# A change to a kernel

A Trainium2 kernel in Tile. Each change is traced through the code before it is run; then its result is given, and at the end why.

## The inputs

From the reference program:

~~~python
D_MODEL = 1024
BATCH = 1
SEQ = 512
DEPTH = 1
CHUNK = 64
QUERY_BLOCK = 128
HEAD_DIM = 64
SB_HEADS = 8
RW_HEADS = 8
BRANCH_WIDTH = 512
N_BRANCHES = 2
DECAY_LORA = 64
ICLR_LORA = 64
GATE_LORA = 160
D_FF = 2816
CONV_WIDTH = 3
NORM_EPS = 1e-6
GN_EPS = 64e-5
SB_COLS = 3 * BRANCH_WIDTH
RW_COLS = 3 * BRANCH_WIDTH + DECAY_LORA + ICLR_LORA + GATE_LORA
GATE_COLS = N_BRANCHES * D_MODEL
IN_COLS = SB_COLS + RW_COLS + GATE_COLS
kernel_name = "stickbreak_rwkv7_gated_hybrid"
_drawn_inputs = setup_inputs
def setup_inputs(seed: int = 0) -> dict:
    key = jax.random.key(seed)
    ks = jax.random.split(key, 26)
    L = DEPTH
    def nrm(k, shape, scale):
        return scale * jax.random.normal(k, shape, jnp.float32)
    def gain(k, shape):
        return 1.0 + 0.02 * jax.random.normal(k, shape, jnp.float32)
    return {
        "x": jax.random.normal(ks[0], (BATCH, SEQ, D_MODEL), jnp.float32),
        "attn_norm_g": gain(ks[1], (L, D_MODEL)),
        "w_in": nrm(ks[2], (L, D_MODEL, IN_COLS), D_MODEL ** -0.5),
        "q_norm_g": gain(ks[3], (L, HEAD_DIM)),
        "k_norm_g": gain(ks[4], (L, HEAD_DIM)),
        "rwkv_shift_mu": jax.random.uniform(ks[5], (L, RW_COLS), jnp.float32),
        "decay_base": jax.random.uniform(ks[6], (L, BRANCH_WIDTH), jnp.float32, minval=-6.0, maxval=1.0),
        "decay_up": nrm(ks[7], (L, DECAY_LORA, BRANCH_WIDTH), 0.5 * DECAY_LORA ** -0.5),
        "iclr_base": jax.random.uniform(ks[8], (L, BRANCH_WIDTH), jnp.float32, minval=-1.0, maxval=1.0),
        "iclr_up": nrm(ks[9], (L, ICLR_LORA, BRANCH_WIDTH), 0.5 * ICLR_LORA ** -0.5),
        "out_gate_up": nrm(ks[10], (L, GATE_LORA, BRANCH_WIDTH), GATE_LORA ** -0.5),
        "key_k": 0.85 + 0.02 * jax.random.normal(ks[11], (L, BRANCH_WIDTH), jnp.float32),
        "key_a": gain(ks[12], (L, BRANCH_WIDTH)),
        "bonus_rk": nrm(ks[13], (L, RW_HEADS, HEAD_DIM), 0.1),
        "group_norm_w": gain(ks[14], (L, BRANCH_WIDTH)),
        "group_norm_b": nrm(ks[15], (L, BRANCH_WIDTH), 0.02),
        "branch_gate_b": nrm(ks[16], (L, N_BRANCHES, D_MODEL), 0.02),
        "w_branch": nrm(ks[17], (L, N_BRANCHES, BRANCH_WIDTH, D_MODEL), BRANCH_WIDTH ** -0.5),
        "w_out": nrm(ks[18], (L, D_MODEL, D_MODEL), D_MODEL ** -0.5),
        "ffn_norm_g": gain(ks[19], (L, D_MODEL)),
        "w_ffn_up": nrm(ks[20], (L, D_MODEL, 2 * D_FF), D_MODEL ** -0.5),
        "ffn_conv_w": nrm(ks[21], (L, CONV_WIDTH, 2 * D_FF), CONV_WIDTH ** -0.5),
        "ffn_conv_b": nrm(ks[22], (L, 2 * D_FF), 0.02),
        "w_ffn_down": nrm(ks[23], (L, D_FF, D_MODEL), D_FF ** -0.5),
    }
def setup_inputs(seed=0):
    import zlib
    import numpy as np
    out = dict(_drawn_inputs(seed))
    spreads = {}
    factors = {'attn_norm_g': 3.549,
     'q_norm_g': 200.0,
     'k_norm_g': 200.0,
     'decay_up': 7.688,
     'key_k': 200.0,
     'key_a': 8.0,
     'group_norm_w': 185.15,
     'group_norm_b': 191.933,
     'branch_gate_b': 8.0,
     'ffn_norm_g': 21.847,
     'ffn_conv_b': 22.493}
    for name, (base, spread) in spreads.items():
        noise = np.random.default_rng([zlib.crc32(name.encode()), seed]).standard_normal(out[name].shape)
        drawn = base * np.exp(spread * noise) if base else spread * noise
        out[name] = __import__('jax').numpy.asarray(drawn.astype(out[name].dtype))
    for name, factor in factors.items():
        out[name] = (out[name] * factor).astype(out[name].dtype)
    return out
~~~

## The kernel

This version passes the check below.

~~~python
import math
from contextlib import ExitStack
import concourse.bass as bass
import concourse.tile as tile
from concourse import mybir
from concourse._compat import with_exitstack
F32 = mybir.dt.float32
F32R = mybir.dt.float32r
BF16 = mybir.dt.bfloat16
AF = mybir.ActivationFunctionType
ALU = mybir.AluOpType
PSUM = bass.MemoryType.PSUM
DRAM = bass.MemoryType.DRAM
P = 128
D = 1024
T = 512
KT = D // P
BW = 512
DFF = 2816
NFF = DFF // P
SBC = 3 * BW
RWC = 3 * BW + 64 + 64 + 160
GOFF = SBC + RWC
CH = 64
NC = T // CH
GAM = math.exp(-0.5)
NORM_EPS = 1e-6
GN_EPS = 64e-5
NEG = -1.0e30
_SPEC = [("ag", 8), ("fg", 8), ("mu", 15), ("db", 4), ("ib", 4), ("keyk", 4), ("keya", 4), ("rk", 4),
         ("gw", 4), ("gb", 4), ("bg", 16), ("cw0", 44), ("cw1", 44), ("cw2", 44), ("cb", 44),
         ("qg", 1), ("kg", 1)]
VOFF = {}
_o = 0
for _n, _w in _SPEC:
    VOFF[_n] = _o
    _o += _w
NVEC = _o
_ORDER = mybir.DependencyInfo(mybir.DependencyClass.NoSync, mybir.DependencyReason.DATA)
SET_LE = "natural_log_exp_and_others"
SET_SG = "sigmoid_and_others"
SET_SI = "silu_and_others"
@with_exitstack
def hybrid_block(ctx: ExitStack, tc: tile.TileContext, xT, w_in, vecs, decay_up, iclr_up, out_gate_up,
                 w_branch, w_out, w_up, w_down, out):
    nc = tc.nc
    V, A, G, PE = nc.vector, nc.scalar, nc.gpsimd, nc.tensor
    state = {"load": None, "members": [], "funcs": ()}
    def load_set(name, funcs):
        ld = A.preload_act_table_set(name)
        for m in state["members"]:
            tc.add_manual_dep(ld.ins, m.name, _ORDER, reason="table set order")
        state["load"], state["members"], state["funcs"] = ld, [], funcs
    def act(o, i, func, **kw):
        ins = A.activation(o, i, func, **kw)
        if func in (AF.Exp, AF.Ln, AF.Sigmoid, AF.Tanh, AF.Silu):
            assert func in state["funcs"], func
            tc.add_manual_dep(ins.ins, state["load"].ins.name, _ORDER, reason="table set order")
            state["members"].append(ins.ins)
        return ins
    def f(ap):
        return ap.bitcast(F32)
    cpool = ctx.enter_context(tc.tile_pool(name="const", bufs=1))
    keep = ctx.enter_context(tc.tile_pool(name="keep", bufs=1))
    wpool = ctx.enter_context(tc.tile_pool(name="w", bufs=2))
    dram = ctx.enter_context(tc.tile_pool(name="dram", bufs=2, space=DRAM))
    psd = ctx.enter_context(tc.tile_pool(name="psd", bufs=2, space=PSUM))
    vec = cpool.tile([P, NVEC], F32, name="vec")
    A.dma_start(vec, vecs)
    ident = cpool.tile([P, P], F32, name="ident")
    ones = cpool.tile([P, P], F32, name="ones")
    bo = cpool.tile([P, P], F32, name="bo")
    cen = cpool.tile([P, P], F32, name="cen")
    id2 = cpool.tile([P, CH], F32, name="id2")
    maskq = cpool.tile([P, P], F32, name="maskq")
    ntri = cpool.tile([P, P], F32R, name="ntri")
    none_ = cpool.tile([P, P], F32R, name="none")
    idb = cpool.tile([P, P], BF16, name="idb")
    mskb = cpool.tile([P, P], BF16, name="mskb")
    rst = cpool.tile([P, T], F32, name="rst")
    eps_n = cpool.tile([P, 1], F32, name="eps_n")
    eps_g = cpool.tile([P, 1], F32, name="eps_g")
    tmpc = keep.tile([P, P], F32, tag="rs2", name="tmpc")
    V.memset(ones, 1.0)
    V.memset(eps_n, NORM_EPS)
    V.memset(eps_g, GN_EPS)
    G.memset(ident, 0.0)
    G.affine_select(out=ident, in_=ident, compare_op=ALU.not_equal, fill=1.0, base=0,
                    pattern=[[-1, P]], channel_multiplier=1)
    V.memset(bo, 0.0)
    V.memset(bo[0:64, 0:64], 1.0)
    V.memset(bo[64:128, 64:128], 1.0)
    V.scalar_tensor_tensor(cen, bo, -1.0 / 64.0, ident, op0=ALU.mult, op1=ALU.add)
    V.tensor_copy(id2[0:64], ident[0:64, 0:64])
    V.tensor_copy(id2[64:128], ident[64:128, 64:128])
    V.memset(maskq, 1.0)
    for half in range(2):
        rows = slice(64 * half, 64 * half + 64)
        G.affine_select(out=maskq[rows, 0:64], in_=maskq[rows, 0:64], compare_op=ALU.is_ge, fill=0.0,
                        base=0, pattern=[[1, 64]], channel_multiplier=-1)
        G.affine_select(out=maskq[rows, 64:128], in_=maskq[rows, 64:128], compare_op=ALU.is_gt, fill=0.0,
                        base=0, pattern=[[1, 64]], channel_multiplier=-1)
    V.memset(tmpc, -1.0)
    V.tensor_copy(none_, tmpc)
    G.affine_select(out=tmpc, in_=tmpc, compare_op=ALU.is_ge, fill=0.0, base=0,
                    pattern=[[-1, P]], channel_multiplier=1)
    V.tensor_copy(ntri, tmpc)
    V.tensor_copy(idb, ident)
    mz = keep.tile([P, P], F32, tag="rs2", name="mz")
    V.memset(mz, 0.0)
    G.affine_select(out=mz, in_=mz, compare_op=ALU.is_gt, fill=NEG, base=0,
                    pattern=[[1, P]], channel_multiplier=-1)
    V.tensor_copy(mskb, mz)
    V.memset(rst, 1.0)
    V.memset(rst.rearrange("p (c t) -> p c t", t=CH)[:, :, CH - 1 : CH], 0.0)
    def vcol(n, i=0, w=1):
        return vec[:, VOFF[n] + i : VOFF[n] + i + w]
    mu1 = cpool.tile([P, 15], F32, name="mu1")
    V.tensor_scalar(mu1, vcol("mu", 0, 15), -1.0, 1.0, op0=ALU.mult, op1=ALU.add)
    ndb = cpool.tile([P, 8], F32, name="ndb")
    V.tensor_scalar(ndb, vcol("db", 0, 8), -1.0, None, op0=ALU.mult)
    ka1 = cpool.tile([P, 4], F32, name="ka1")
    V.tensor_scalar(ka1, vcol("keya", 0, 4), -1.0, 1.0, op0=ALU.mult, op1=ALU.add)
    qg8 = cpool.tile([P, 1], F32, name="qg8")
    V.tensor_scalar(qg8, vcol("qg"), 0.125, None, op0=ALU.mult)
    lup = cpool.tile([P, BW], F32, name="lup")
    ogu0 = cpool.tile([P, BW], F32, name="ogu0")
    ogu1 = cpool.tile([32, BW], F32, name="ogu1")
    A.dma_start(lup[0:64], decay_up)
    A.dma_start(lup[64:128], iclr_up)
    A.dma_start(ogu0, out_gate_up[0:128])
    A.dma_start(ogu1, out_gate_up[128:160])
    def load_w(src, nk):
        raw = wpool.tile([P, KT, P], F32, tag="wraw", name="wraw")
        nc.sync.dma_start(raw[:, 0:nk], src.rearrange("(k p) c -> p k c", p=P))
        hi = wpool.tile([P, KT, P], F32R, tag="whi", name="whi")
        lo = wpool.tile([P, KT, P], F32R, tag="wlo", name="wlo")
        A.copy(hi[:, 0:nk], raw[:, 0:nk])
        V.tensor_tensor(lo[:, 0:nk], raw[:, 0:nk], f(hi[:, 0:nk]), op=ALU.subtract)
        return hi, lo
    def split(hi, lo, src):
        A.copy(hi, src)
        V.tensor_tensor(lo, src, f(hi), op=ALU.subtract)
    def mm3(ps, w, acts, first=True, last=True):
        hi, lo = w
        n = len(acts)
        for k, (ah, al) in enumerate(acts):
            PE.matmul(ps, hi[:, k, :], ah, start=(first and k == 0), stop=False)
            PE.matmul(ps, hi[:, k, :], al, start=False, stop=False)
            PE.matmul(ps, lo[:, k, :], ah, start=False, stop=(last and k == n - 1))
    def bank(pool=None, tag="pd"):
        return (pool or psd).tile([P, T], F32, tag=tag, name=tag)
    hhi = keep.tile([P, KT, T], F32R, tag="hhi", name="hhi")
    hlo = keep.tile([P, KT, T], F32R, tag="hlo", name="hlo")
    load_set(SET_LE, (AF.Exp, AF.Ln))
    def inv_rms_bcast(rs, tmp, tiles, pool):
        acc = pool.tile([P, T], F32, tag="ssa", name="ssa")
        for k, t_ in enumerate(tiles):
            if k == 0:
                act(acc, t_, AF.Square)
            else:
                sq = pool.tile([P, T], F32, tag="ssq", name="ssq", bufs=2)
                act(sq, t_, AF.Square)
                V.tensor_tensor(acc, acc, sq, op=ALU.add)
        ps = bank()
        PE.matmul(ps, ones, acc, start=True, stop=True)
        act(tmp, ps, AF.Ln, scale=1.0 / D, bias=eps_n)
        act(rs, tmp, AF.Exp, scale=-0.5)
    with tc.tile_pool(name="p0", bufs=1) as p0:
        xt = p0.tile([P, KT, T], F32, name="xt")
        for k in range(0, KT, 2):
            nc.sync.dma_start(xt[:, k : k + 2], xT[k * P : (k + 2) * P].rearrange("(k p) t -> p k t", p=P))
        rs = p0.tile([P, T], F32, name="rs")
        tmp0 = p0.tile([P, T], F32, name="tmp0")
        inv_rms_bcast(rs, tmp0, [xt[:, k] for k in range(KT)], p0)
        for k in range(KT):
            hr = p0.tile([P, T], F32, tag="hr", name="hr", bufs=3)
            V.scalar_tensor_tensor(hr, xt[:, k], vcol("ag", k), rs, op0=ALU.mult, op1=ALU.mult)
            split(hhi[:, k], hlo[:, k], hr)
    h_acts = [(hhi[:, k], hlo[:, k]) for k in range(KT)]
    def project(c0):
        w = load_w(w_in[:, c0 : c0 + P], KT)
        ps = bank()
        mm3(ps, w, h_acts)
        return ps
    def shift_evac(dst, ps, mi, n=P):
        act(dst[0:n], ps[0:n], AF.Identity, scale=mu1[0:n, mi : mi + 1])
        V.scalar_tensor_tensor(dst[0:n, 1:T], ps[0:n, 0 : T - 1], vcol("mu", mi)[0:n], dst[0:n, 1:T],
                               op0=ALU.mult, op1=ALU.add)
    wal = keep.tile([P, T], F32, tag="rs2", name="wal")
    gl0 = cpool.tile([P, T], F32, name="gl0")
    gl1 = cpool.tile([32, T], F32, name="gl1")
    load_set(SET_SG, (AF.Sigmoid, AF.Tanh))
    RW0 = SBC
    ps = project(RW0 + 3 * BW)
    shift_evac(wal, ps, 12)
    act(wal[0:64], wal[0:64], AF.Tanh)
    ps = project(RW0 + 3 * BW + 128)
    shift_evac(gl0, ps, 13)
    act(gl0, gl0, AF.Sigmoid)
    ps = project(RW0 + 3 * BW + 256)
    shift_evac(gl1, ps, 14, 32)
    act(gl1, gl1, AF.Sigmoid)
    load_set(SET_LE, (AF.Exp, AF.Ln))
    o_sb = [keep.tile([P, T], F32, tag=f"o{i}", name=f"o{i}") for i in range(4)]
    o_rw = [keep.tile([P, T], F32, tag=f"o{i + 4}", name=f"o{i + 4}") for i in range(4)]
    ph1 = ExitStack()
    atp = ph1.enter_context(tc.tile_pool(name="at", bufs=1))
    rwp = ph1.enter_context(tc.tile_pool(name="rw", bufs=1))
    psr = ph1.enter_context(tc.tile_pool(name="psr", bufs=3, space=PSUM))
    psz = ph1.enter_context(tc.tile_pool(name="psz", bufs=2, space=PSUM))
    pso = ph1.enter_context(tc.tile_pool(name="pso", bufs=1, space=PSUM))
    TT = rwp.tile([64, 16, 64], F32, name="TT")
    G.memset(TT[32:64, :, 0:32], 0.0)
    def tmp(i):
        return rwp.tile([P, T], F32, tag=f"t{i}", name=f"t{i}")
    def rw_prep(p):
        d = {}
        pk = project(RW0 + BW + p * P)
        k = tmp(0)
        shift_evac(k, pk, 4 + p)
        pr_ = project(RW0 + p * P)
        r = tmp(1)
        shift_evac(r, pr_, p)
        pv = project(RW0 + 2 * BW + p * P)
        ARV = rwp.tile([P, NC, 3, CH], F32, tag="ARV", name="ARV", bufs=2)
        BK = rwp.tile([P, NC, 2, CH], F32, tag="BK", name="BK", bufs=1)
        vv = ARV[:, :, 2, :]
        pvc = pv.rearrange("p (c t) -> p c t", t=CH)
        act(vv, pvc, AF.Identity, scale=mu1[:, 8 + p : 9 + p])
        mv = vcol("mu", 8 + p)
        V.scalar_tensor_tensor(vv[:, :, 1:CH], pvc[:, :, 0 : CH - 1], mv, vv[:, :, 1:CH],
                               op0=ALU.mult, op1=ALU.add)
        V.scalar_tensor_tensor(vv[:, 1:NC, 0:1], pvc[:, 0 : NC - 1, CH - 1 : CH], mv, vv[:, 1:NC, 0:1],
                               op0=ALU.mult, op1=ALU.add)
        sic = rwp.tile([P, 2, T], F32, tag="sic", name="sic")
        for j in range(2):
            pl = bank(psr, "pr")
            PE.matmul(pl, lup[64 * j : 64 * j + 64, p * P : (p + 1) * P], wal[64 * j : 64 * j + 64, :],
                      start=True, stop=True)
            act(sic[:, j], pl, AF.Exp, scale=-1.0, bias=ndb[:, 4 * j + p : 4 * j + p + 1])
        V.tensor_scalar(sic, sic, 1.0, None, op0=ALU.add)
        V.reciprocal(sic, sic)
        s, ic = sic[:, 0], sic[:, 1]
        c = tmp(2)
        V.tensor_tensor_scan(c[:, ::-1], rst[:, ::-1], s[:, ::-1], 0.0, op0=ALU.mult, op1=ALU.add)
        fx = tmp(3)
        V.tensor_tensor(fx, c, s, op=ALU.subtract)
        GC = rwp.tile([P, NC, 1], F32, tag="GC", name="GC", bufs=2)
        act(GC, c.rearrange("p (c t) -> p c t", t=CH)[:, :, 0:1], AF.Exp, scale=-GAM)
        e1 = c
        act(e1, c, AF.Exp, scale=GAM)
        e2 = tmp(4)
        act(e2, fx, AF.Exp, scale=GAM)
        e3 = fx
        act(e3, fx, AF.Exp, scale=-GAM)
        def c3(a):
            return a.rearrange("p (c t) -> p c t", t=CH)
        sq = tmp(5)
        act(sq, k, AF.Square, scale=vcol("keyk", p))
        pn = bank(psr, "pr")
        PE.matmul(pn, bo, sq, start=True, stop=True)
        V.tensor_scalar(sq, pn, 1.0e-24, None, op0=ALU.max)
        act(sq, sq, AF.Ln)
        act(sq, sq, AF.Exp, scale=-0.5)
        kk = tmp(6)
        V.scalar_tensor_tensor(kk, k, vcol("keyk", p), sq, op0=ALU.mult, op1=ALU.mult)
        V.scalar_tensor_tensor(ARV[:, :, 1, :], c3(kk), -1.0, c3(e1), op0=ALU.mult, op1=ALU.mult)
        V.tensor_tensor(ARV[:, :, 0, :], c3(r), c3(e2), op=ALU.mult)
        V.tensor_tensor(kk, kk, ic, op=ALU.mult)
        V.tensor_tensor(BK[:, :, 0, :], c3(kk), c3(e3), op=ALU.mult)
        V.tensor_scalar(ic, ic, vcol("keya", p), ka1[:, p : p + 1], op0=ALU.mult, op1=ALU.add)
        V.tensor_tensor(k, k, ic, op=ALU.mult)
        V.tensor_tensor(BK[:, :, 1, :], c3(k), c3(e3), op=ALU.mult)
        rkb = rwp.tile([P, T], F32, tag="rkb", name="rkb", bufs=2)
        V.scalar_tensor_tensor(rkb, r, vcol("rk", p), k, op0=ALU.mult, op1=ALU.mult)
        d.update(ARV=ARV, BK=BK, GC=GC, rkb=rkb)
        return d
    def rw_stage1(d):
        ARV, BK = d["ARV"], d["BK"]
        sc = dram.tile([2, 16, 32, 32], F32, tag="sc", name="sc")
        d["QA"] = []
        for hf in range(2):
            QA = rwp.tile([P, 4, 2, 256], F32, tag="QA", name="QA", bufs=4)
            d["QA"].append(QA)
            for c2 in range(2):
                pp = [bank(psr, "pr"), bank(psr, "pr")]
                for h in range(2):
                    hr = slice(64 * h, 64 * h + 64)
                    for j in range(2):
                        c = 4 * hf + 2 * c2 + j
                        PE.matmul(pp[h][:, j * P : (j + 1) * P], BK[hr, c].rearrange("p s t -> p (s t)"),
                                  ARV[hr, c, 0:2].rearrange("p s t -> p (s t)"), start=True, stop=True)
                    V.tensor_tensor(QA[:, 2 * c2 : 2 * c2 + 2, h, 64:192],
                                    pp[h][:, 0:256].rearrange("p (j n) -> p j n", j=2),
                                    maskq[:, None, :].broadcast_to([P, 2, P]), op=ALU.mult)
                for j in range(2):
                    c = 4 * hf + 2 * c2 + j
                    PE.transpose(pp[j][:, 256:384], BK[:, c].rearrange("p s t -> p (s t)"), ident)
                    PE.transpose(pp[j][:, 384:512], ARV[:, c, 1:3].rearrange("p s t -> p (s t)"), ident)
                    A.copy(QA[:, 2 * c2 + j].rearrange("p h (s n) -> p s h n", s=4)[:, 0:4:3],
                           pp[j][:, 256:512].rearrange("p (s h n) -> p s h n", s=2, h=2))
            for b in range(2):
                nc.sync.dma_start(
                    sc[b, hf * 8 : hf * 8 + 8].rearrange("q i t -> i q t"),
                    QA[32 * b : 32 * b + 32].rearrange("p c h n -> p (c h) n")[:, :, 128 + 32 * b : 160 + 32 * b])
        d["sc"] = sc
    def rw_solve(d):
        E = G
        N = rwp.tile([32, 32, 32], F32, tag="N", name="N")
        nc.sync.dma_start(N, d["sc"].rearrange("b q i t -> (b q) i t"))
        U = rwp.tile([32, 32, 32], F32, tag="U", name="U")
        tm = rwp.tile([32, 256], F32, tag="tm", name="tm")
        E.memset(U, 0.0)
        E.memset(U.rearrange("p i t -> p (i t)")[:, ::33], 1.0)
        for s in range(31):
            n = 31 - s
            tv = tm[:, : (s + 1) * n].rearrange("p (i t) -> p i t", i=s + 1)
            E.tensor_tensor(tv, U[:, 0 : s + 1, s : s + 1].broadcast_to([32, s + 1, n]),
                            N[:, s : s + 1, s + 1 :].broadcast_to([32, s + 1, n]), op=ALU.mult)
            E.tensor_tensor(U[:, 0 : s + 1, s + 1 :], U[:, 0 : s + 1, s + 1 :], tv, op=ALU.add)
        ut = rwp.tile([16, 32, 32], F32, tag="N", name="ut")
        V.tensor_copy(ut, U[0:16].rearrange("p i t -> p t i"))
        su = dram.tile([2, 16, 32, 32], F32, tag="su", name="su")
        st = dram.tile([16, 32, 32], F32, tag="st", name="st")
        nc.sync.dma_start(su.rearrange("b q i t -> (b q) i t"), U)
        nc.sync.dma_start(st, ut)
        d["su"], d["st"] = su, st
    def rw_stage2(d):
        for b in range(2):
            nc.sync.dma_start(TT[32 * b : 32 * b + 32, :, 32 * b : 32 * b + 32],
                              d["su"][b].rearrange("q i t -> i q t"))
        U1 = rwp.tile([64, 16, 32], F32, tag="U1", name="U1")
        nc.sync.dma_start(U1[0:32], d["st"].rearrange("q i t -> i q t"))
        d["U1"] = U1
        QAs, U1, ARV = d["QA"], d["U1"], d["ARV"]
        pa = bank(psr, "pr")
        for q in range(16):
            QA = QAs[q // 8]
            PE.matmul(pa[32:64, q * 32 : q * 32 + 32], QA[0:32, (q % 8) // 2, q % 2, 160:192], U1[0:32, q],
                      start=True, stop=True)
        a1 = U1
        V.tensor_copy(a1[32:64].rearrange("p q n -> p (q n)"), pa[32:64])
        pu = bank(psr, "pr")
        for q in range(16):
            PE.matmul(pu[0:32, q * 32 : q * 32 + 32], a1[32:64, q], TT[32:64, q, 32:64], start=True, stop=True)
        V.tensor_copy(TT[0:32, :, 32:64], pu[0:32].rearrange("p (q n) -> p q n", q=16))
        d["MY"] = []
        for hf in range(2):
            QA = QAs[hf]
            pl = bank(psr, "pr")
            for q in range(8):
                PE.matmul(pl[0:64, q * 64 : q * 64 + 64], QA[64:128, q // 2, q % 2, 128:192],
                          QA[64:128, q // 2, q % 2, 192:256], start=True, stop=True)
            A.copy(QA[0:64].rearrange("p c h n -> p (c h) n")[:, :, 128:192],
                   pl[0:64].rearrange("p (q n) -> p q n", q=8))
            for c2 in range(2):
                px = bank(psr, "pr")
                for q in range(4):
                    ci, h = 2 * c2 + q // 2, q % 2
                    PE.matmul(px[0:64, q * P : (q + 1) * P], TT[:, hf * 8 + c2 * 4 + q],
                              QA[0:64, ci, h, 128:256], start=True, stop=True)
                pxv = px[0:64].rearrange("p (q n) -> p q n", q=4)
                qv = QA[0:64].rearrange("p c h n -> p (c h) n")[:, c2 * 4 : c2 * 4 + 4]
                A.copy(qv[:, :, 192:256], pxv[:, :, 0:64])
                V.tensor_copy(qv[:, :, 128:192], pxv[:, :, 64:128])
            pm = bank(psr, "pr")
            for ci in range(4):
                for h in range(2):
                    PE.matmul(pm[64 * h : 64 * h + 64, ci * P : (ci + 1) * P], QA[0:64, ci, h, 128:192],
                              QA[0:64, ci, h, 0:128], start=True, stop=True)
            MY = rwp.tile([P, 4, P], F32, tag="MY", name="MY", bufs=2)
            pmv = pm.rearrange("p (c n) -> p c n", c=4)
            V.tensor_tensor(MY[:, :, 0:64], pmv[:, :, 0:64], id2[:, None, :].broadcast_to([P, 4, 64]), op=ALU.add)
            V.tensor_tensor(MY[:, :, 64:128], pmv[:, :, 64:128], ARV[:, hf * 4 : hf * 4 + 4, 0, :], op=ALU.add)
            d["MY"].append(MY)
    def rw_state(d):
        Y = rwp.tile([P, T], F32, tag="Y", name="Y", bufs=1)
        S = None
        for c in range(NC):
            QA, MY, ci = d["QA"][c // 4], d["MY"][c // 4], c % 4
            if c < NC - 1:
                pS = bank(psr, "pr")
                for h in range(2):
                    hr = slice(64 * h, 64 * h + 64)
                    PE.matmul(pS[hr, 0:64], QA[:, ci, h, 0:64], QA[:, ci, h, 192:256],
                              start=True, stop=(c == 0))
                    if c > 0:
                        PE.matmul(pS[hr, 0:64], MY[hr, ci, 0:64], S[hr], start=False, stop=True)
            py = bank(psr, "pr")
            for h in range(2):
                hr = slice(64 * h, 64 * h + 64)
                PE.matmul(py[hr, 0:64], QA[:, ci, h, 192:256], QA[:, ci, h, 64:128], start=True, stop=(c == 0))
                if c > 0:
                    PE.matmul(py[hr, 0:64], S[hr], MY[hr, ci, 64:128], start=False, stop=True)
            if c < NC - 1:
                Sn = rwp.tile([P, CH], F32, tag="S", name="S", bufs=2)
                V.tensor_scalar(Sn, pS[:, 0:64], d["GC"][:, c + 1], None, op0=ALU.mult)
            A.copy(Y[:, c * CH : (c + 1) * CH], py[:, 0:64])
            if c < NC - 1:
                S = Sn
        d["Y"] = Y
    def rw_norm(p, d):
        pd_ = bank(psr, "pr")
        PE.matmul(pd_, cen, d["Y"], start=True, stop=True)
        sq = tmp(5)
        act(sq, pd_, AF.Square)
        yn = tmp(6)
        V.tensor_scalar(yn, pd_, vcol("gw", p), None, op0=ALU.mult)
        pv = bank(psr, "pr")
        PE.matmul(pv, bo, sq, start=True, stop=True)
        act(sq, pv, AF.Ln, scale=1.0 / 64.0, bias=eps_g)
        act(sq, sq, AF.Exp, scale=-0.5)
        V.tensor_tensor(yn, yn, sq, op=ALU.mult)
        pb = bank(psr, "pr")
        PE.matmul(pb, bo, d["rkb"], start=True, stop=True)
        V.tensor_tensor(sq.rearrange("p (c t) -> p c t", t=CH), pb.rearrange("p (c t) -> p c t", t=CH),
                        d["ARV"][:, :, 2, :], op=ALU.mult)
        V.scalar_tensor_tensor(yn, yn, vcol("gb", p), sq, op0=ALU.add, op1=ALU.add)
        pg = bank(psr, "pr")
        PE.matmul(pg, ogu0[:, p * P : (p + 1) * P], gl0, start=True, stop=False)
        PE.matmul(pg, ogu1[:, p * P : (p + 1) * P], gl1, start=False, stop=True)
        V.tensor_tensor(o_rw[p], pg, yn, op=ALU.mult)
    def attention(p):
        qk = []
        for j, g in ((0, qg8), (1, vcol("kg"))):
            ps = project(j * BW + p * P)
            raw = atp.tile([P, T], F32, tag=f"raw{j}", name=f"raw{j}")
            A.copy(raw, ps)
            sq = atp.tile([P, T], F32, tag="sq", name="sq")
            act(sq, ps, AF.Square)
            pn = bank()
            PE.matmul(pn, bo, sq, start=True, stop=True)
            act(sq, pn, AF.Ln, scale=1.0 / 64.0, bias=eps_n)
            act(sq, sq, AF.Exp, scale=-0.5)
            V.scalar_tensor_tensor(raw, raw, g, sq, op0=ALU.mult, op1=ALU.mult)
            qk.append(raw)
        qh, kh = qk
        ps = project(2 * BW + p * P)
        vT = atp.tile([P, T], F32, tag="e", name="vT", bufs=2)
        A.copy(vT, ps)
        pt = bank()
        for b in range(4):
            PE.transpose(pt[:, b * P : (b + 1) * P], vT[:, b * P : (b + 1) * P], ident)
        vt = atp.tile([P, 4, P], F32, tag="vt", name="vt")
        A.copy(vt, pt.rearrange("p (b n) -> p b n", b=4))
        po = bank(pso, "po")
        for h in range(2):
            hr = slice(64 * h, 64 * h + 64)
            sph, spl = [None] * 4, [None] * 4
            for j in range(3, -1, -1):
                n = T - P * j
                z = bank(psz, "pz")
                PE.matmul(z[:, 0:n], kh[hr, j * P : (j + 1) * P], qh[hr, j * P : T], start=True, stop=True)
                PE.matmul(z[:, 0:P], idb, mskb, start=False, stop=True, skip_group_check=True)
                e = atp.tile([P, T], F32, tag="e", name="e", bufs=2)
                act(e[:, 0:n], z[:, 0:n], AF.Abs)
                act(e[:, 0:n], e[:, 0:n], AF.Exp, scale=-1.0)
                act(e[:, 0:n], e[:, 0:n], AF.Ln, bias=1.0)
                V.scalar_tensor_tensor(e[:, 0:n], z[:, 0:n], 0.0, e[:, 0:n], op0=ALU.max, op1=ALU.add)
                sph[j] = atp.tile([P, n], F32R, tag=f"sph{j}", name=f"sph{j}")
                spl[j] = atp.tile([P, n], F32R, tag=f"spl{j}", name=f"spl{j}")
                split(sph[j], spl[j], e[:, 0:n])
                for i in range(3, j, -1):
                    o = (i - j) * P
                    PE.matmul(z[:, o:n], none_, sph[i], start=False, stop=True,
                              skip_group_check=True)
                    PE.matmul(z[:, o:n], none_, spl[i], start=False, stop=True,
                              skip_group_check=True)
                PE.matmul(z[:, 0:n], ntri, sph[j], start=False, stop=True,
                              skip_group_check=True)
                PE.matmul(z[:, 0:n], ntri, spl[j], start=False, stop=True, skip_group_check=True)
                w = atp.tile([P, T], F32, tag="wt", name="wt", bufs=1)
                act(w[:, 0:n], z[:, 0:n], AF.Exp)
                PE.matmul(po[hr, j * P : T], vt[:, j, hr], w[:, 0:n], start=(j == 3), stop=(j == 0),
                          skip_group_check=True)
        A.copy(o_sb[p], po)
    ds_ = {}
    def front(p):
        rw_stage1(ds_[p])
        rw_solve(ds_[p])
    def back(p):
        rw_stage2(ds_[p])
        rw_state(ds_[p])
        rw_norm(p, ds_[p])
    ds_[0] = rw_prep(0)
    front(0)
    ds_[1] = rw_prep(1)
    attention(0)
    for p in range(1, 4):
        front(p)
        back(p - 1)
        if p < 3:
            ds_[p + 1] = rw_prep(p + 1)
        attention(p)
    back(3)
    ph1.close()
    load_set(SET_SG, (AF.Sigmoid, AF.Tanh))
    ph2 = ExitStack()
    p2 = ph2.enter_context(tc.tile_pool(name="p2", bufs=1, reuse_waits="tile"))
    oh = p2.tile([P, 8, T], F32R, name="oh")
    ol = p2.tile([P, 8, T], F32R, name="ol")
    for i, t_ in enumerate(o_sb + o_rw):
        split(oh[:, i], ol[:, i], t_)
    mh = p2.tile([P, KT, T], F32R, name="mh")
    ml = p2.tile([P, KT, T], F32R, name="ml")
    for c in range(KT):
        terms = []
        for b in range(2):
            w = load_w(w_in[:, GOFF + b * D + c * P : GOFF + b * D + (c + 1) * P], KT)
            pg = bank()
            mm3(pg, w, h_acts)
            g = p2.tile([P, T], F32, tag="g", name="g", bufs=5)
            act(g, pg, AF.Identity, bias=vcol("bg", b * KT + c))
            act(g, g, AF.Sigmoid)
            w = load_w(w_branch[b, :, c * P : (c + 1) * P], 4)
            pu = bank()
            mm3(pu, w, [(oh[:, 4 * b + k], ol[:, 4 * b + k]) for k in range(4)])
            V.tensor_tensor(g, pu, g, op=ALU.mult)
            terms.append(g)
        V.tensor_tensor(terms[0], terms[0], terms[1], op=ALU.add)
        split(mh[:, c], ml[:, c], terms[0])
    load_set(SET_LE, (AF.Exp, AF.Ln))
    m_acts = [(mh[:, k], ml[:, k]) for k in range(KT)]
    x2 = [keep.tile([P, T], F32, tag=f"o{i}", name=f"x2_{i}") for i in range(KT)]
    h2h = keep.tile([P, KT, T], F32R, tag="hhi", name="h2h")
    h2l = keep.tile([P, KT, T], F32R, tag="hlo", name="h2l")
    for c in range(KT):
        xr = p2.tile([P, T], F32, tag="xr", name="xr", bufs=2)
        nc.sync.dma_start(xr, xT[c * P : (c + 1) * P])
        w = load_w(w_out[:, c * P : (c + 1) * P], KT)
        ps = bank()
        mm3(ps, w, m_acts)
        V.tensor_tensor(x2[c], ps, xr, op=ALU.add)
        xg = p2.tile([P, T], F32, tag="xg", name="xg", bufs=2)
        act(xg, x2[c], AF.Identity, scale=vcol("fg", c))
        split(h2h[:, c], h2l[:, c], xg)
    rs2 = keep.tile([P, T], F32, tag="rs2", name="rs2")
    tmp2 = p2.tile([P, T], F32, name="tmp2")
    inv_rms_bcast(rs2, tmp2, x2, p2)
    h2_acts = [(h2h[:, k], h2l[:, k]) for k in range(KT)]
    ph2.close()
    load_set(SET_SI, (AF.Silu,))
    p3 = ctx.enter_context(tc.tile_pool(name="p3", bufs=2))
    dh = p3.tile([P, NFF, T], F32R, name="dh", bufs=1)
    dl = p3.tile([P, NFF, T], F32R, name="dl", bufs=1)
    for b in range(NFF):
        cv = []
        for j in range(2):
            blk = j * NFF + b
            w = load_w(w_up[:, blk * P : (blk + 1) * P], KT)
            ps = bank()
            mm3(ps, w, h2_acts)
            u = p3.tile([P, T], F32, tag="u", name="u")
            V.tensor_tensor(u, ps, rs2, op=ALU.mult)
            c_ = p3.tile([P, T], F32, tag=f"cv{j}", name=f"cv{j}")
            act(c_, u, AF.Identity, scale=vcol("cw2", blk), bias=vcol("cb", blk))
            V.scalar_tensor_tensor(c_[:, 1:T], u[:, 0 : T - 1], vcol("cw1", blk), c_[:, 1:T],
                                   op0=ALU.mult, op1=ALU.add)
            V.scalar_tensor_tensor(c_[:, 2:T], u[:, 0 : T - 2], vcol("cw0", blk), c_[:, 2:T],
                                   op0=ALU.mult, op1=ALU.add)
            cv.append(c_)
        act(cv[0], cv[0], AF.Silu)
        V.tensor_tensor(cv[0], cv[0], cv[1], op=ALU.mult)
        split(dh[:, b], dl[:, b], cv[0])
    for c in range(KT):
        ps = bank()
        for k0 in range(0, NFF, KT):
            nk = min(KT, NFF - k0)
            w = load_w(w_down[k0 * P : (k0 + nk) * P, c * P : (c + 1) * P], nk)
            mm3(ps, w, [(dh[:, k0 + k], dl[:, k0 + k]) for k in range(nk)], first=(k0 == 0), last=(k0 + nk == NFF))
        V.tensor_tensor(x2[c], ps, x2[c], op=ALU.add)
        nc.sync.dma_start(out[c * P : (c + 1) * P], x2[c])
def _layout(inp):
    import numpy as np
    def col(a, n):
        return np.ascontiguousarray(np.asarray(a).reshape(n, P).T)
    mu = np.asarray(inp["rwkv_shift_mu"])[0]
    mu_p = np.concatenate([mu, np.zeros(15 * P - mu.size, mu.dtype)])
    cw = np.asarray(inp["ffn_conv_w"])[0]
    g = lambda n: np.asarray(inp[n])[0]
    cols = {"ag": col(g("attn_norm_g"), 8), "fg": col(g("ffn_norm_g"), 8), "mu": col(mu_p, 15),
            "db": col(g("decay_base"), 4), "ib": col(g("iclr_base"), 4), "keyk": col(g("key_k"), 4),
            "keya": col(g("key_a"), 4), "rk": col(g("bonus_rk"), 4), "gw": col(g("group_norm_w"), 4),
            "gb": col(g("group_norm_b"), 4), "bg": col(g("branch_gate_b"), 16),
            "cw0": col(cw[0], 44), "cw1": col(cw[1], 44), "cw2": col(cw[2], 44), "cb": col(g("ffn_conv_b"), 44),
            "qg": np.tile(g("q_norm_g"), 2)[:, None], "kg": np.tile(g("k_norm_g"), 2)[:, None]}
    vecs = np.ascontiguousarray(np.concatenate([cols[n] for n, _ in _SPEC], axis=1))
    return {"xT": np.ascontiguousarray(np.asarray(inp["x"])[0].T), "w_in": g("w_in"), "vecs": vecs,
            "decay_up": g("decay_up"), "iclr_up": g("iclr_up"), "out_gate_up": g("out_gate_up"),
            "w_branch": g("w_branch"), "w_out": g("w_out"), "w_up": g("w_ffn_up"), "w_down": g("w_ffn_down")}
def kernel(**inputs):
    import numpy as np
    import concourse.bacc as bacc
    from concourse.bass_utils import run_bass_kernel_spmd
    nc = bacc.Bacc("TRN2", target_bir_lowering=False, num_devices=1)
    arrays, args = {}, {}
    for name, a in _layout(inputs).items():
        a = np.ascontiguousarray(a)
        arrays[f"in_{name}"] = a
        args[name] = nc.dram_tensor(f"in_{name}", a.shape, mybir.dt.from_np(a.dtype), kind="ExternalInput").ap()
    args["out"] = nc.dram_tensor("out_T", (D, T), F32, kind="ExternalOutput").ap()
    with tile.TileContext(nc) as tc:
        hybrid_block(tc, **args)
    r = run_bass_kernel_spmd(nc, [arrays], core_ids=[0])
    return np.ascontiguousarray(r.results[0]["out_T"].T)[None]
~~~

## The check

Each version is built for the chip and then run in the instruction-level simulator with its race detector on. The run must end, and the outputs must be finite and agree with the reference within bounds. A version can fail by a data race, a semaphore race, a deadlock, NaN or inf, wrong values, a read of memory that it has not written, or a refusal by the build. The simulator fills memory that was never written with NaN and refuses most reads of bytes that still belong to an earlier tile. Tile gives a tile its slot at its first write; tiles of one tag take their slots in the order in which the code first writes them, while other ready work may be reordered; a deadlock over slots is found when the kernel is built.

## Change 1, to the kernel above

~~~diff
--- before.py
+++ after.py
@@ -58,6 +58,7 @@
             tc.add_manual_dep(ins.ins, state["load"].ins.name, _ORDER, reason="table set order")
             state["members"].append(ins.ins)
         return ins
+    pin = tc.keep_in_program_order
     def f(ap):
         return ap.bitcast(F32)
     cpool = ctx.enter_context(tc.tile_pool(name="const", bufs=1))
@@ -319,26 +320,30 @@
             E.tensor_tensor(tv, U[:, 0 : s + 1, s : s + 1].broadcast_to([32, s + 1, n]),
                             N[:, s : s + 1, s + 1 :].broadcast_to([32, s + 1, n]), op=ALU.mult)
             E.tensor_tensor(U[:, 0 : s + 1, s + 1 :], U[:, 0 : s + 1, s + 1 :], tv, op=ALU.add)
+        d["U"] = U
+    def rw_tail(d):
+        U = d["U"]
         ut = rwp.tile([16, 32, 32], F32, tag="N", name="ut")
-        V.tensor_copy(ut, U[0:16].rearrange("p i t -> p t i"))
+        pin(V.tensor_copy(ut, U[0:16].rearrange("p i t -> p t i")))
         su = dram.tile([2, 16, 32, 32], F32, tag="su", name="su")
         st = dram.tile([16, 32, 32], F32, tag="st", name="st")
-        nc.sync.dma_start(su.rearrange("b q i t -> (b q) i t"), U)
+        pin(nc.sync.dma_start(su.rearrange("b q i t -> (b q) i t"), U))
         nc.sync.dma_start(st, ut)
-        d["su"], d["st"] = su, st
-    def rw_stage2(d):
         for b in range(2):
             nc.sync.dma_start(TT[32 * b : 32 * b + 32, :, 32 * b : 32 * b + 32],
-                              d["su"][b].rearrange("q i t -> i q t"))
+                              su[b].rearrange("q i t -> i q t"))
         U1 = rwp.tile([64, 16, 32], F32, tag="U1", name="U1")
-        nc.sync.dma_start(U1[0:32], d["st"].rearrange("q i t -> i q t"))
+        nc.sync.dma_start(U1[0:32], st.rearrange("q i t -> i q t"))
         d["U1"] = U1
+    def rw_stage2(d):
         QAs, U1, ARV = d["QA"], d["U1"], d["ARV"]
         pa = bank(psr, "pr")
         for q in range(16):
             QA = QAs[q // 8]
-            PE.matmul(pa[32:64, q * 32 : q * 32 + 32], QA[0:32, (q % 8) // 2, q % 2, 160:192], U1[0:32, q],
-                      start=True, stop=True)
+            mm = PE.matmul(pa[32:64, q * 32 : q * 32 + 32], QA[0:32, (q % 8) // 2, q % 2, 160:192], U1[0:32, q],
+                           start=True, stop=True)
+            if q == 0:
+                pin(mm)
         a1 = U1
         V.tensor_copy(a1[32:64].rearrange("p q n -> p (q n)"), pa[32:64])
         pu = bank(psr, "pr")
@@ -480,6 +485,7 @@
         rw_stage1(ds_[p])
         rw_solve(ds_[p])
     def back(p):
+        rw_tail(ds_[p])
         rw_stage2(ds_[p])
         rw_state(ds_[p])
         rw_norm(p, ds_[p])
~~~

### Trace

1. The diff, hunk by hunk.
- Hunk 1 binds `pin = tc.keep_in_program_order`. It touches no buffer.
- Hunk 2, first part: `rw_solve` ends with `d["U"] = U`. The statements after the 31-step loop become `rw_tail(d)`: the copy into `ut` (pool `rwp`, tag `"N"`), the DRAM tiles `su` and `st`, and their two stores.
- Hunk 2, second part: the loads into `TT` and `U1`, formerly the head of `rw_stage2`, also go into `rw_tail`, using the local names `su` and `st`.
- Hunk 2, third part: `pin` is applied to the `ut` copy, to the `su` store and to the q = 0 matmul into `pa`. Shapes and indices are unchanged.
- Hunk 3: `back(p)` calls `rw_tail(ds_[p])` before `rw_stage2`.

2. New names. `d["U"]` is set in `rw_solve(d)`, which `front(p)` calls before `back(p)` for every p (front(0) before the loop, back(0) in trip p = 1, back(3) after it). `d["U1"]` is set in `rw_tail` before `rw_stage2` reads it. `d["su"]` and `d["st"]` are read nowhere else. Names resolve. The body of `keep_in_program_order` is not printed, so its exact effect is left open; below it is treated as able only to add ordering.

3. Operands. The copy `V.tensor_copy(ut, U[0:16].rearrange("p i t -> p t i"))` is the same SBUF-to-SBUF access on partitions 0 to 15. The `TT` and `U1` loads have the same slices, with `su[b]` for `d["su"][b]`. The matmul `pa[32:64, ...]` keeps its operands. No new operand form, and no extra space: the set of tags and shapes is the same.

4. Where the tail now stands. Program order before: solve(0), its copy and stores, prep(1), attention(0), front(1), back(0). Program order after: solve(0), prep(1), attention(0), stage1(1), solve(1), tail(0), stage2(0), and so on. So the tail of p = 0 moves behind the whole solve of p = 1. The question is which tiles now live across solve(1).

5. Slots of the tags involved. `rwp` is `tc.tile_pool(name="rw", bufs=1)`. `N = rwp.tile([32, 32, 32], F32, tag="N", name="N")` has no `bufs=`, so tag `"N"` has one slot. `U = rwp.tile(..., tag="U", name="U")` likewise has one. `ut = rwp.tile([16, 32, 32], F32, tag="N", name="ut")` shares the single slot of `"N"`. Tag `"tm"` also has one slot, used only inside the solve. Tag `"U1"` is separate from `"U"`.

6. First-write order within `"N"`. Before the change: N(0), ut(0), N(1), ut(1), N(2), ... After: N(0) in front(0), N(1) in front(1), ut(0) in back(0), N(2) in front(2), ut(1) in back(1), N(3), ut(2), ut(3). Within `"U"`: U(0), U(1), U(2), U(3), as before.

7. First trip, front(0). The load into N(0) takes the slot of `"N"`. `E.memset(U, 0.0)` gives U(0) the slot of `"U"`. For s = 0, n = 31, `tm` holds 31 elements; for s = 15, i = 16 and n = 16, 256 elements, the full width of `tm`; for s = 30, n = 1, 31 elements. After s = 30 the last reader of N(0) is done, so N(0) is free. U(0) is not: its remaining readers are the `ut` copy and the `su` store in tail(0), which the code now writes after front(1).

8. Second trip, p = 1, front(1). stage1(1) fills `QA` tiles three and four of four and writes `sc`; nothing there needs `"N"` or `"U"`. `nc.sync.dma_start(N, ...)` for N(1): the slot of `"N"` was left by N(0), and by the order in step 6 N(1) is next. It gets the slot. Then `E.memset(U, 0.0)` for U(1): the single slot of `"U"` belongs to U(0) until all of U(0)'s accessors have run, tail(0) included. So U(1) waits for `V.tensor_copy(ut, U[0:16]...)` and the `su` store of tail(0).

9. Can tail(0) be brought forward, since Tile may reorder ready work? The copy reads U(0), which is finished, but its write to ut(0) is a first write and needs the slot of `"N"`. That slot holds N(1), which precedes ut(0) in first-write order. N(1) is freed only after its readers, the multiplies `E.tensor_tensor(tv, U[...], N[...], op=ALU.mult)` of solve(1) for s = 0 to 30. Each of those reads U(1), which has not been written because it has no slot.

10. The ring, written out:
- memset of U(1) needs U(0) released;
- U(0) released needs the copy U(0) into ut(0);
- that copy needs ut(0)'s slot, so N(1) released;
- N(1) released needs solve(1)'s multiplies;
- those need U(1), so the memset of U(1).

Every edge comes from a single-slot tag or a data dependency. Could ut(0) take the slot ahead of N(1)? Same-tag tiles are first written in code order, so no; the `pin` on the copy can only hold it later, not earlier. The ring stands on every schedule.

11. Did the former code have the ring? There the copy into ut(0) came straight after solve(0): ut(0) took the slot after N(0), its store to `st` freed it, and both reads of U(0) preceded U(1) in code. N(1) then waited only for the `st` store. No ring, so the fault is new with the move.

12. Even apart from `ut`, the `su` store is another reader of U(0) written after U(1)'s memset. It alone could be hoisted, if its `pin` permits; it does not by itself decide the matter. The copy does.

13. Remaining places, briefly. `TT` is written by tail(p) and read by stage2(p); tail(p+1) comes after stage2(p) in code, so the tracked accesses order the reuse. `U1` is one slot, freed by stage2 of the same p before the next tail. DRAM round trips `su` to `TT` and `st` to `U1` remain tracked tiles; the Trainium skill's DMA page says two DMAs on one queue are not ordered in completion and need the semaphore, which Tile supplies from the tile dependency. The pinned first matmul reads `U1[0:32, 0]` after its load. The PSUM tag `"pr"` is used in the same order. None of these yields an earlier failure.

14. Weighing. The only fault found is the slot cycle between tags `"U"` and `"N"` at front(1)/tail(0), certain and met while the schedule is being built, before any value is computed. The forecast is a deadlock, expected at U(1)'s first write with ut(0) queued behind N(1).

Verdict before the run: it deadlocks (chance of passing: 3 in 100).

### Result

The version deadlocked.

~~~text
DeadlockException: Deadlock detected!
Tile U_1096 (needed by I-1098, InstMemset from kernel.py::315) is waiting for a slot of tag 'U' (without tag= or offset=, a tile's tag is its name) of pool 'rw' (bufs=1); all of that tag's slots are held by U_542.
Tile ut_1162 (needed by I-1163, InstTensorCopy from kernel.py::327) is waiting for a slot of tag 'N' of pool 'rw' (bufs=1); all of that tag's slots are held by N_1094.
Tile ARV_1492 (needed by I-1494, InstActivation from kernel.py::55) is waiting for a slot of tag 'ARV' (without tag= or offset=, a tile's tag is its name) of pool 'rw' (bufs=2); all of that tag's slots are held by ARV_435, ARV_707.
Tile pd_2218 (needed by I-2219, InstMatmult from kernel.py::149) is waiting for a slot of tag 'pd' (without tag= or offset=, a tile's tag is its name) of pool 'psd' (bufs=2); all of that tag's slots are held by pd_1467, pd_2184.
Tile t0_2209 (needed by I-2210, InstActivation from kernel.py::55) is waiting for a slot of tag 't0' (without tag= or offset=, a tile's tag is its name) of pool 'rw' (bufs=1); all of that tag's slots are held by t0_1424.
Tile whi_2321 (needed by I-2323, InstTensorCopy from kernel.py::139) is waiting for a slot of tag 'whi' (without tag= or offset=, a tile's tag is its name) of pool 'w' (bufs=2); all of that tag's slots are held by whi_2214, whi_2248.
Tile wraw_2399 (needed by I-2400, InstDMACopy from kernel.py::136) is waiting for a slot of tag 'wraw' (without tag= or offset=, a tile's tag is its name) of pool 'w' (bufs=2); all of that tag's slots are held by wraw_2319, wraw_2359.
If the tiles on a line above must be live at the same time, raise bufs= for their tag or give some of them another tag.
  line 609, in kernel: with tile.TileContext(nc) as tc:
~~~

## Trying a fix

Step 10 found it: `U_1096` waits on `U_542`, whose copy into `ut_1162` waits on `N_1094`. The fault is `ut` sharing tag "N" behind N(1). Another "U" slot needs 4096 bytes; about 992 remain of 208 KiB. Tag "sic" is equally large and free after `rw_prep`.

~~~diff
--- before.py
+++ after.py
@@ -324,5 +324,5 @@
     def rw_tail(d):
         U = d["U"]
-        ut = rwp.tile([16, 32, 32], F32, tag="N", name="ut")
+        ut = rwp.tile([16, 32, 32], F32, tag="sic", name="ut")
         pin(V.tensor_copy(ut, U[0:16].rearrange("p i t -> p t i")))
         su = dram.tile([2, 16, 32, 32], F32, tag="su", name="su")
~~~

First writes in "sic" become sic(0), sic(1), ut(0), sic(2), and so on; sic(1) ends in `rw_prep(1)`, so the copy no longer needs solve(1). U(0) can then release to U(1), at no added space. The risk is `pin`: if it held the copy or `su` store behind solve(1) on Pool, the ring would stay. The message lists the copy as waiting for a slot, which speaks against that. Chance of passing: 82 in 100.

The patched version passed the check.

The run confirms that `ut` in tag "sic" ends the deadlock and that the `pin` calls do not hold the copy behind the second solve; the patched version was not run on a chip. The patch cures the fault. As in the kernel before change 1, the `U` of solve(p+1) waits for the copy and `su` store of p, through the one "U" slot. New with the patch, from p = 2 on, `sic` in `rw_prep` waits for `ut`'s store to `st`.

## Why change 1 failed

The rule that decides is the one under The check: tiles of one tag are first written in code order, and a slot deadlock is found at build. A reader written after the next tile's first write may still run before it, but only if its own output can get a slot without that next tile's work.

In the original kernel the copy stood directly after its own solve loop, so `ut` came before the next `N`.

On a chip. The build stops while the instructions are being ordered, so no program exists and nothing reaches a chip.

The trace in hindsight. Steps 8 to 10 decided it and hold. Steps 2 and 12 left the body of `keep_in_program_order` open. The patched run settles that the pins alone do not deadlock, since they remain in that version. It also bears out step 12: there the `su` store is still written after the next `U`'s memset, and the build finds an order. The trace named no second fault, and the patched version shows none among the places of step 13.

To carry over. When a change moves a reader of a tile past the first write that needs that tile's slot again, list the first writes per tag in code order. Then check whether anything that reader waits for, the slot of its own output included, needs work that itself waits for that first write.
